# A change to a kernel

A Trainium2 kernel in raw Bass. Each change is traced through the code before it is run; then its result is given, and at the end why.

## The inputs

From the reference program:

~~~python
D_MODEL = 1024
BATCH = 1
SEQ = 256
DEPTH = 1
CHUNK = 64
EPS = 1e-6
N_BRANCH = 2
CONV_DIM = D_MODEL
CONV_WIDTH = 3
SSM_EXPAND = 2
D_SSM = SSM_EXPAND * D_MODEL
SSM_HEAD_DIM = 64
SSM_HEADS = D_SSM // SSM_HEAD_DIM
SSM_GROUPS = 8
SSM_STATE = 128
SSM_CONV_WIDTH = 4
SSM_CONV_DIM = D_SSM + 2 * SSM_GROUPS * SSM_STATE
DT_MIN = 1e-3
DT_MAX = 1e-1
D_FF = 4 * D_MODEL
N_MOD = 6
HEAD_DIM = 64
FOX_HEADS = 8
DIFF_HEADS = 4
FOX_WIDTH = FOX_HEADS * HEAD_DIM
DIFF_WIDTH = DIFF_HEADS * 2 * HEAD_DIM
MIX_WIDTH = FOX_WIDTH + DIFF_WIDTH
IN_WIDTH = 3 * FOX_WIDTH + FOX_HEADS + 3 * DIFF_WIDTH
D_FF_2 = ((8 * D_MODEL // 3 + 255) // 256) * 256
BLOCK_Q = 128
_drawn_inputs = setup_inputs
def setup_inputs(seed=0):
    out = dict(first_inputs(seed))
    for name, value in second_inputs(seed + 1).items():
        if name != "x":
            out[name + "_2"] = value
    return out
def setup_inputs(seed=0):
    import zlib
    import numpy as np
    out = dict(_drawn_inputs(seed))
    spreads = {}
    factors = {'ssm_conv_b': 8.0,
     'd_skip': 7.037,
     'ssm_norm_w': 3.275,
     'ln1_g_2': 8.0,
     'ln2_g_2': 8.0,
     'b_f_2': 8.0,
     'fox_qk_g_2': 8.0,
     'diff_qk_g_2': 8.0,
     'diff_lam_2': 3.197,
     'diff_norm_g_2': 26.428}
    for name, (base, spread) in spreads.items():
        noise = np.random.default_rng([zlib.crc32(name.encode()), seed]).standard_normal(out[name].shape)
        drawn = base * np.exp(spread * noise) if base else spread * noise
        out[name] = __import__('jax').numpy.asarray(drawn.astype(out[name].dtype))
    for name, factor in factors.items():
        out[name] = (out[name] * factor).astype(out[name].dtype)
    return out
~~~

## The kernel

This version passes the check below. Parts that the changes do not touch are left out, as marked.

~~~python
from contextlib import ExitStack
import numpy as np
import concourse.bass as bass
from concourse import mybir
F32 = mybir.dt.float32
F32R = mybir.dt.float32r
I32 = mybir.dt.int32
ALU = mybir.AluOpType
ACT = mybir.ActivationFunctionType
AX_X = mybir.AxisListType.X
P = 128
T = 256
TT = T // P
D = 1024
KB = D // P
CW = 256
NB = CW // P
DSSM = 2 * D
HEADS = 32
GROUPS = 8
HD = 64
DFF1 = 4 * D
DFF2 = 2816
EPS = 1e-6
NEG = -1.0e30
LAM_INIT = 0.2
NRAW, NHL, NACC, NF = 3, 3, 3, 4
U1, YC, YS, MG, U2, HID, U3, MX, U4, HID2 = 0, 8, 16, 32, 40, 48, 80, 88, 96, 104
class Step:
    def __init__(self, kind, j, src, kts, cols, act, kt0=0, k=0, nk=1):
        self.kind, self.j, self.src, self.kts, self.cols = kind, j, src, kts, cols
        self.act, self.kt0, self.k, self.nk = act, kt0, k, nk
        self.tokens_out = kind in ("dt", "fv", "dv", "fg")
        self.last = k == nk - 1
        self.g = None
def plan(a):
    steps = []
    def add(kind, j, w, r0, rows, c0, cols, act, kt0=0, k=0, nk=1):
        steps.append(Step(kind, j, w[r0:r0 + rows, c0:c0 + cols], rows // P, cols, act, kt0, k, nk))
    w_in = a["w_in"][0]
    GL, CB, CC, CX, Z, XBC = 0, 2 * D, 3 * D, 4 * D, 5 * D, 5 * D + DSSM
    DT = XBC + DSSM + 2 * GROUPS * P
# ... lines 43 to 66 left out
    for kind, j, c0 in (("dq", 0, 1544), ("dq", 1, 1800), ("dk", 0, 2056), ("dk", 1, 2312),
                        ("dv", 0, 2568), ("dv", 1, 2824), ("fg", 0, 1536), ("fq", 0, 0), ("fk", 0, 512),
                        ("fq", 1, 256), ("fk", 1, 768), ("fv", 0, 1024), ("fv", 1, 1280)):
# ... lines 70 to 87 left out
def build(nc, a, out):
    steps = plan(a)
    NS = len(steps)
    first = {}
    for n, s in enumerate(steps):
        first.setdefault((s.kind, s.j, s.k), n)
    start_of = {}
    for n, s in enumerate(steps):
        start_of.setdefault(s.kind, n)
    QK_ORDER = [(s.kind, s.j) for s in steps if s.kind in ("dq", "dk", "fq", "fk")]
    X0, C0, Z0, I0 = (start_of[k] for k in ("xbc", "cc", "z", "dq"))
    SCAN0 = C0 + 1
    NADA = 6 * D // CW
    ada_after = {}
    n_ada = 8
    for n in range(2, NS, 2):
        if n_ada < 2 * NADA:
            if n_ada == NADA and n < 38:
                continue
            ada_after[n] = n_ada
            n_ada += 1
    MOD1_AT, MOD2_AT = 36, max(ada_after) + 2
    stream = [("step", 0), ("step", 1)] + [("ada", n) for n in range(8)]
    for n in range(2, NS):
        stream.append(("step", n))
        if n - 2 in ada_after:
            stream.append(("ada", ada_after[n - 2]))
    for n in sorted(ada_after):
        if ("ada", ada_after[n]) not in stream:
            stream.append(("ada", ada_after[n]))
    raw_at = {item: r for r, item in enumerate(stream)}
    with ExitStack() as ctx, ExitStack() as programs:
        def sb(name, shape, dt=F32, stack=ctx):
            return stack.enter_context(nc.sbuf_tensor(name, shape, dt))
        sems = {}
        class Sems:
            def __call__(self, name):
                if name not in sems:
                    sems[name] = ctx.enter_context(nc.semaphore(name))
                return sems[name]
        S = Sems()
        raw = sb("raw", [P, NRAW, KB, CW])
# ... lines 130 to 135 left out
        cact = sb("cact", [P, 16])
        mod = sb("mod", [P, 96])
# ... lines 138 to 140 left out
        ones = sb("ones", [P, P])
# ... lines 142 to 146 left out
        eps = sb("eps", [P, 1])
        fr = sb("fr", [P, NF, T])
        stg = sb("stg", [P, 2, T + 3])
        cv = sb("cv", [P, 2, T])
        cct = sb("cct", [P, 2, T])
        gt = sb("gt", [P, 2, T])
        sq = sb("sq", [P, 4, T])
        rt = sb("rt", [P, 2, T])
        rb = sb("rb", [P, 2, T])
        seg = sb("seg", [P, 2, 3 * P])
        ex = sb("ex", [P, 2, 3 * P])
        sc = sb("sc", [P, 2, 3 * P])
        nmx = sb("nmx", [P, 2, 2])
        rs = sb("rs", [P, 2, 2])
        rr = sb("rr", [P, 2, 2])
        dtr = cct[:, :, :].rearrange("p a b -> p (a b)")[:, 0:6 * TT * HEADS]\
            .rearrange("p (a b) -> p a b", b=TT * HEADS)
        dt_sb = sb("dt_sb", [P, TT, HEADS])
        dta = sb("dta", [P, TT, HEADS])
        nac = sb("nac", [P, TT, HEADS])
        hb = sb("hb", [P, 3, HEADS])
        nega = sb("nega", [P, HEADS])
        dsk = sb("dsk", [P, HEADS // 2])
        bf = sb("bf", [P, 8])
# ... lines 171 to 198 left out
        acc = [ctx.enter_context(nc.psum_tensor(f"acc{i}", [P, 512], F32)) for i in range(NACC)]
        M0, M1, M2, M3, M4 = (ctx.enter_context(nc.psum_tensor(f"m{i}", [P, 512], F32)) for i in range(5))
        c_cols, ln_cols, ada_b = par[:, 0, 0:16], par[:, 0, 16:32], par[:, 0, 32:128]
        conv_w, norm_w, final_w = par[:, 1, 0:24], par[:, 1, 24:40], par[:, 1, 40:48]
        ln2_cols, ssm_b, qk_gain, dn_gain = par[:, 1, 48:64], par[:, 1, 64:96], par[:, 1, 96:100], par[:, 1, 100:101]
        ssm_w = par[:, 2, :]
        SH = [mod[:, 0:8], mod[:, 24:32], None, mod[:, 48:56], mod[:, 72:80]]
        SCL = [mod[:, 8:16], mod[:, 32:40], None, mod[:, 56:64], mod[:, 80:88]]
        GATE = [mod[:, 16:24], mod[:, 40:48], mod[:, 64:72], mod[:, 88:96]]
        LN = [ln_cols[:, 0:8], ln_cols[:, 8:16], None, ln2_cols[:, 0:8], ln2_cols[:, 8:16]]
        NORM_U = [U1, U2, None, U3, U4]
        NEG_LAM = small[:, 0:1]
        def dest(i):
            for base, hi, lo, n0 in ((HID2, hidh, hidl, 0), (U4, uh, ul, 0), (MX, mxh, mxl, None), (U3, uh, ul, 0),
                                     (HID, hidh, hidl, 0), (U2, uh, ul, 0), (MG, ych, ycl, 0), (YS, ysh, ysl, 0),
                                     (YC, ych, ycl, 0), (U1, uh, ul, 0)):
                if i >= base:
                    b = i - base
                    if n0 is None:
                        b = (b + 4) % 8
                    return hi[:, b, :], lo[:, b, :]
        def operands(base):
            return {U1: (uh, ul), YC: (ych, ycl), YS: (ysh, ysl), MG: (ych, ycl), U2: (uh, ul), HID: (hidh, hidl),
                    U3: (uh, ul), MX: (mxh, mxl), U4: (uh, ul), HID2: (hidh, hidl)}[base]
        def raw_of(item, s=None):
            slot = raw_at[item] % NRAW
            return raw[:, slot, 0:s.kts, 0:s.cols] if s else raw[:, slot, :, :]
        def wait_raw(eng, item):
            r = raw_at[item]
            eng.wait_ge(S(f"raw_in{r % NRAW}"), 16 * (r // NRAW + 1))
        rows = seg[:, :, :].rearrange("p a (b c) -> p (a b) c", c=P)
        N_PAR, N_VEC = 18, 5
        N_CONST = 20
        def drained(s, nb):
            i = NB * s.j + nb
            if s.kind in ("dq", "dk", "fq", "fk"):
                return "qk_raw", NB * QK_ORDER.index((s.kind, s.j)) + nb + 1
            return {
                "dt": ("dt_z", nb + 1), "fg": ("fg_z", nb + 1), "xbc": ("cv_init", i + 1), "cc": ("cc_out", i + 1),
                "cx": ("cx_in", i + 1), "cb": ("f_ready", YC + i + 1), "gc": ("gate", i + 1), "gs": ("gate", 9 + i),
                "co": ("gate_used", i + 1), "so": ("gate_used", 9 + i), "z": ("sz_done", i + 1),
                "wo": ("x_ready", KB + i + 1), "dn": ("x_ready", 2 * KB + i + 1), "o2": ("x_ready", 4 * KB + i + 1),
                "d2": ("x_ready", 5 * KB + i + 1), "up": ("relu", i + 1), "gt": ("silu_g", i + 1),
                "u2": ("f_ready", HID2 + i + 1), "dv": ("v_out", i + 1), "fv": ("v_out", 5 + i),
            }[s.kind]
        def product_of(w):
            if not 0 <= w < 16 or (w < 8 and w % 2 == 0):
                return None
            return w // 2 if w < 8 else w - 4
# ... lines 248 to 250 left out
        def wait_step(eng, n):
            if steps[n].last:
                eng.wait_ge(S("acc_ready"), steps[n].g + NB)
            else:
                eng.wait_ge(S("part_done"), unfinished[n + 1])
        def row_loads():
            st = rows
            def vec(name, n):
                ap = a[name]
                return ap[0].rearrange("(b f) -> b f", f=P) if len(ap.shape) == 2 else ap.rearrange("(b f) -> b f", f=P)
            return [
                (st[0:8, 0, :], vec("c", 8)), (st[8:16, 0, :], vec("c_2", 8)),
                (st[16:24, 0, :], vec("ln1", 8)), (st[24:32, 0, :], vec("ln2", 8)),
                (st[32:80, 0, :], vec("b_ada", 48)), (st[80:128, 0, :], vec("b_ada_2", 48)),
                (st[0:24, 1, :], a["conv_w"][0].rearrange("k (b f) -> (k b) f", f=P)),
                (st[24:40, 1, :], vec("ssm_norm_w", 16)), (st[40:48, 1, :], vec("final_norm", 8)),
                (st[48:56, 1, :], vec("ln1_g_2", 8)), (st[56:64, 1, :], vec("ln2_g_2", 8)),
                (st[64:96, 1, :], vec("ssm_conv_b", 32)),
                (st[96:98, 1, 0:HD], a["fox_qk_g_2"][0]), (st[96:98, 1, HD:P], a["fox_qk_g_2"][0]),
                (st[98:100, 1, 0:HD], a["diff_qk_g_2"][0]), (st[98:100, 1, HD:P], a["diff_qk_g_2"][0]),
                (st[100:101, 1, :], a["diff_norm_g_2"]),
                (st[:, 2, :], a["ssm_conv_w"][0].rearrange("k (b f) -> (k b) f", f=P)),
            ]
        def row_vectors():
            return [(hb[:, 0, :], a["dt_bias"].to_broadcast([P, HEADS])), (hb[:, 1, :], a["a_log"].to_broadcast([P, HEADS])),
                    (hb[:, 2, :], a["d_skip"].to_broadcast([P, HEADS])), (bf[:, :], a["b_f_2"].to_broadcast([P, 8])),
                    (lamw[:, :, :].rearrange("p a b -> p (a b)"),
                     a["diff_lam_2"].rearrange("o a b -> o (a b)").to_broadcast([P, 4 * HD]))]
        block = programs.enter_context(nc.Block())
        @block.sync
        def _(sp):
            x_tok = xdt[:, :, 0:D]
            sp.dma_start(x_tok, a["x"][0].rearrange("(a p) d -> p a d", p=P)).then_inc(S("x_in"), 16)
            sp.wait_ge(S("par_zero"), 1)
            for dst, src in row_loads():
                sp.dma_start(dst, src).then_inc(S("par_in"), 16)
            for r, item in enumerate(stream):
                if r == 1:
                    for dst, src in row_vectors():
                        sp.dma_start(dst, src).then_inc(S("vec_in"), 16)
                if r >= NRAW:
                    kind, n = stream[r - NRAW]
                    if kind == "step":
                        sp.wait_ge(S("lo_ready"), n + 1)
                    else:
                        sp.wait_ge(S("ada_used"), n + 1)
                kind, n = item
                if kind == "step":
                    s = steps[n]
                    dst, src = raw_of(item, s), s.src
                else:
                    w, c = (a["w_ada"][0], n) if n < NADA else (a["w_ada_2"][0], n - NADA)
                    dst, src = raw_of(item), w[:, c * CW:(c + 1) * CW]
                sp.dma_start(dst, src.rearrange("(k p) n -> p k n", p=P)).then_inc(S(f"raw_in{r % NRAW}"), 16)
            for b in range(KB):
                sp.wait_ge(S("out_ready"), b + 1)
                sp.dma_start(out[0].rearrange("(a p) d -> p a d", p=P)[:, :, b * P:(b + 1) * P],
                             outb[:, :, b * P:(b + 1) * P]).then_inc(S("out_done"), 16)
            sp.wait_ge(S("out_done"), 16 * KB)
        @block.gpsimd
        def _(pool):
            pool.memset(rows[:, 0:3, :], 0.0).then_inc(S("par_zero"), 1)
            pool.memset(ident[:, :], 0.0).then_inc(S("pc"), 1)
            pool.memset(ones[:, :], 1.0).then_inc(S("pc"), 1)
            pool.memset(blk64[:, :], 0.0).then_inc(S("pc"), 1)
            pool.memset(tri[:, :], 1.0).then_inc(S("pc"), 1)
# ... lines 317 to 342 left out
            def lo_part(i):
                hi, lo = dest(i)
                pool.wait_ge(S("act_hi"), i + 1)
                pool.tensor_tensor(lo, fr[:, i % NF, :], hi.bitcast(F32), ALU.subtract).then_inc(S("act_lo"), 1)
# ... lines 347 to 381 left out
                if s.kind == "o2" and s.j == 0:
                    for i in range(MX, U4):
                        lo_part(i)
                if s.kind == "gt" and s.j == 0:
                    for i in range(U4, HID2):
                        lo_part(i)
                if s.kind == "u2":
                    for nb in range(NB):
                        lo_part(HID2 + NB * s.j + nb)
        @block.scalar
        def _(act):
            def split_hi(n):
                s = steps[n]
                wait_raw(act, ("step", n))
                if n >= NHL:
                    wait_step(act, n - NHL)
                act.activation(w_hi[:, n % NHL, 0:s.kts, 0:s.cols], raw_of(("step", n), s), ACT.Copy)\
                   .then_inc(S("hi_ready"), 1)
            def hi_part(i, shift=None):
                hi, _ = dest(i)
                x = fr[:, i % NF, :]
                act.wait_ge(S("f_ready"), i + 1)
                if shift is None:
                    act.activation(hi, x, ACT.Copy).then_inc(S("act_hi"), 1)
                else:
                    act.activation(hi, x, ACT.Identity, bias=shift)
                    act.activation(x, x, ACT.Identity, bias=shift).then_inc(S("act_hi"), 1)
            def x_square(i):
                act.wait_ge(S("x_ready"), i + 1)
                if i >= 4:
                    act.wait_ge(S("xsum_done"), i - 3)
                act.activation(sq[:, i % 4, :], xT[:, i % KB, :], ACT.Square).then_inc(S("xsq"), 1)
            def x_root(n):
                act.wait_ge(S("xsum_done"), KB * (n + 1))
                act.activation(rt[:, 0, :], M4[:, 0:T], ACT.Sqrt, bias=eps[:, :], scale=1.0 / D)\
                   .then_inc(S("xroot"), 1)
            def x_norm(n):
                x_root(n)
                if NORM_U[n] is not None:
                    for b in range(KB):
                        hi_part(NORM_U[n] + b, SH[n][:, b:b + 1])
            chain = [0]
            def link(ins):
                chain[0] += 1
                ins.then_inc(S("act_chain"), 1)
                act.wait_ge(S("act_chain"), chain[0])
            def log1p_exp_parts(w, z, k):
                act.wait_ge(S(("dt_z", "fg_z")[k]), NB)
                link(act.activation(w[:, 0, :], z, ACT.Abs))
                act.activation(w[:, 1, :], w[:, 0, :], ACT.Exp, scale=-1.0).then_inc(S("sp_e"), 1)
                act.wait_ge(S("sp_w"), k + 1)
                act.activation(w[:, 3, :], w[:, 2, :], ACT.Ln).then_inc(S("sp_ln"), 1)
            act.wait_ge(S("pc"), N_CONST)
            act.wait_ge(S("par_done"), 1)
            act.activation(cact[:, :], c_cols, ACT.Silu).then_inc(S("cact"), 1)
            for i in range(KB):
                x_square(i)
            split_hi(0)
            split_hi(1)
            act.wait_ge(S("vec_in"), 16 * N_VEC)
            act.activation(nega[:, :], hb[:, 1, :], ACT.Exp).then_inc(S("nega"), 1)
            act.wait_ge(S("lam_dots"), 1)
            act.activation(small[:, 4:6], small[:, 2:4], ACT.Exp).then_inc(S("lam_exp"), 1)
            x_norm(0)
            def attn_tick(m):
                if m < 16:
                    b = m % 2
                    act.wait_ge(S("mx_done"), m + 1)
                    if m >= 2:
                        if product_of(m - 2) is None:
                            act.wait_ge(S("p_done"), m)
                        else:
                            act.wait_ge(S("tr_done"), product_of(m - 2) + 1)
                    act.activation(ex[:, b, 0:P], seg[:, b, 0:P], ACT.Exp, bias=nmx[:, b, 0:1],
                                   accum_out=rs[:, b, 0:1])
                    act.activation(ex[:, b, P:3 * P], seg[:, b, P:3 * P], ACT.Exp, bias=nmx[:, b, 1:2],
                                   accum_out=rs[:, b, 1:2]).then_inc(S("ex_done"), 1)
                c = product_of(m - 2)
                if c is not None:
                    act.wait_ge(S("tr_done"), c + 1)
                    if c >= 2:
                        act.wait_ge(S("pv_done"), c - 1)
                    act.activation(sc[:, c % 2, :], M3[:, 0:3 * P], ACT.Copy).then_inc(S("pt_done"), 1)
                c = product_of(m - 4)
                if c is not None and c < 4:
                    act.wait_ge(S("o_copied"), c + 1)
                    act.activation(sq[:, 0, :], cv[:, c % 2, :], ACT.Square).then_inc(S("osq"), 1)
                c = product_of(m - 5)
                if c is not None and c < 4:
                    act.wait_ge(S("osum"), c + 1)
                    if c:
                        act.wait_ge(S("f_ready"), MX + c)
# ... lines 474 to 480 left out
            def out_copy(b):
                act.wait_ge(S("otr_done"), b + 1)
                act.activation(outb[:, :, b * P:(b + 1) * P], (M3, M4)[b % 2][:, 0:T].rearrange("p (a c) -> p a c", c=P),
                               ACT.Copy).then_inc(S("out_ready"), 1)
            jq = 0
            for n in range(NS):
# ... lines 487 to 494 left out
                for nb in range(NB):
# ... lines 496 to 546 left out
                    if s.kind in ("fv", "dv"):
                        o = (4 * (s.kind == "dv")) * P + s.j * CW
                        act.activation(v[:, nb, o:o + CW], ps, ACT.Copy).then_inc(free, 1)
                    prev = steps[n - 1].kind if n else ""
                    if nb == 0 and prev in ("dq", "dk", "fq", "fk"):
# ... lines 552 to 557 left out
                    if X0 <= n and NB * (n - X0) + nb - 1 in range(32):
# ... lines 559 to 561 left out
                        act.wait_ge(S("conv_done"), i + 1)
                        act.activation(dst, cv[:, i % 2, :], ACT.Silu).then_inc(S("silu_done"), 1)
                    if s.kind == "cb":
                        hi_part(YC + NB * s.j + nb)
# ... lines 566 to 570 left out
                        hi_part(HID2 + NB * s.j + nb)
                    for kind, norm in (("wo", 1), ("dn", 2), ("o2", 4)):
                        if s.kind == kind and s.last:
                            x_square(KB * norm + NB * s.j + nb)
                    q = NB * (n - SCAN0) + nb
                    if 0 <= q < HEADS:
                        if q % 4 == 0:
                            g = q // 4
                            act.wait_ge(S("scores"), g + 1)
                            if g >= 2:
                                act.wait_ge(S("mul_done"), 4 * (g - 1))
                            act.activation(sc[:, g % 2, :], M3[:, 0:3 * P], ACT.Copy).then_inc(S("sc_done"), 1)
                        act.wait_ge(S("seg_done"), q + 1)
                        if q >= 2:
                            act.wait_ge(S("y_done"), q - 1)
                        act.activation(ex[:, q % 2, :], seg[:, q % 2, :], ACT.Exp).then_inc(S("exp_done"), 1)
                    if n >= I0 + 7 and NB * (n - I0 - 7) + nb < 12:
                        attn_tick(NB * (n - I0 - 7) + nb)
                if s.kind == "dt":
# ... lines 590 to 617 left out
        def _(pe):
            free = {}
            def take(bank):
                if bank in free:
                    pe.wait_ge(S(free[bank][0]), free[bank][1])
# ... lines 623 to 628 left out
            for b in range(KB):
                name, bank = (("M1", M1), ("M2", M2), ("M3", M3))[b % 3]
                take(name)
                for t in range(TT):
                    ins = pe.transpose(bank[:, t * P:(t + 1) * P], xdt[:, t, b * P:(b + 1) * P], ident[:, :])
                ins.then_inc(S("xt_done"), 1)
                free[name] = ("x_ready", b + 1)
            def x_sum(i):
                b = i % KB
                if b == 0:
                    take("M4")
                pe.wait_ge(S("xsq"), i + 1)
                pe.matmul(M4[:, 0:T], ones[:, :], sq[:, i % 4, :], start=(b == 0), stop=(b == KB - 1))\
                  .then_inc(S("xsum_done"), 1)
                if b == KB - 1:
                    free["M4"] = ("xroot", i // KB + 1)
            for i in range(KB):
                x_sum(i)
            def ada(n):
                if n == 8:
                    pe.wait_ge(S("mod_done"), 1)
                if n == NADA:
                    pe.wait_ge(S("mod_done"), 2)
                wait_raw(pe, ("ada", n))
                w = raw_of(("ada", n))
                cc = 8 * (n >= NADA)
                for nb in range(NB):
                    col = NB * n + nb
                    for k in range(KB):
                        ins = pe.matmul(M0[:, col:col + 1], w[:, k, nb * P:(nb + 1) * P], cact[:, cc + k:cc + k + 1],
                                        start=(k == 0), stop=(k == KB - 1))
                ins.then_inc(S("ada_used"), 1)
            pe.wait_ge(S("cact"), 1)
            for n in range(8):
                ada(n)
            def product(n, nb):
                s = steps[n]
                g = s.g + nb
                H, L = operands(s.act)
                out_ = acc[g % NACC]
                if nb == 0:
                    pe.wait_ge(S("lo_ready"), n + 1)
                if s.k == 0 and g >= NACC:
                    name, value = drained(*block_of[g - NACC])
                    pe.wait_ge(S(name), value)
                for kt in range(s.kts):
                    need = U4 if s.act == MX else s.act + s.kt0 + kt + 1
                    if need > seen[0]:
                        pe.wait_ge(S("act_lo"), need)
                        seen[0] = need
                    x_hi, x_lo = H[:, s.kt0 + kt, :], L[:, s.kt0 + kt, :]
                    wh, wl = w_hi[:, n % NHL, kt, 0:s.cols], w_lo[:, n % NHL, kt, 0:s.cols]
                    if s.tokens_out:
                        o = out_[:, 0:s.cols]
                        x_hi, x_lo = x_hi[:, nb * P:(nb + 1) * P], x_lo[:, nb * P:(nb + 1) * P]
                        pairs = ((x_hi, wh), (x_hi, wl), (x_lo, wh))
                    else:
                        o = out_[:, 0:T]
                        wh, wl = wh[:, nb * P:(nb + 1) * P], wl[:, nb * P:(nb + 1) * P]
                        pairs = ((wh, x_hi), (wh, x_lo), (wl, x_hi))
                    for i, (l, r) in enumerate(pairs):
                        ins = pe.matmul(o, l, r, start=(s.k == 0 and kt == 0 and i == 0),
                                        stop=(s.last and kt == s.kts - 1 and i == 2))
                if s.last:
                    ins.then_inc(S("acc_ready"), 1)
                elif nb == NB - 1:
                    ins.then_inc(S("part_done"), 1)
            seen = [0]
            block_of = [(s_, nb_) for s_ in steps if s_.k == 0 for nb_ in range(NB)]
            def scan_slot(q):
                if q % 4 == 0 and q < HEADS:
# ... lines 700 to 703 left out
                    B, C = bct[:, g, :], bct[:, GROUPS + g, :]
                    pe.matmul(M3[:, 0:T], B[:, 0:P], C, start=True, stop=True)
                    pe.matmul(M3[:, T:T + P], B[:, P:T], C[:, P:T], start=True, stop=True).then_inc(S("scores"), 1)
                    free["M3"] = ("sc_done", g + 1)
                if q < HEADS:
# ... lines 709 to 712 left out
                    pe.matmul(bank[:, P:T], dta[:, 1, q:q + 1].to_broadcast([P, P]), tri[:, 0:P], start=False,
                              stop=True).then_inc(S("bc_done"), 1)
                h = q - 2
                if 0 <= h < HEADS:
# ... lines 717 to 722 left out
                    pe.matmul(M4[o:o + HD, P:T], xdt[:, 1, h * HD:(h + 1) * HD], ex[:, h % 2, T:T + P], start=False,
                              stop=True).then_inc(S("y_done"), 1)
                    if h % 2:
                        free["M4"] = ("yadd_done", h // 2 + 1)
            def x_transpose(i):
                bank = ("M3", "M4")[i % 2]
                pe.wait_ge(S("silu_done"), 16 + i + 1)
                take(bank)
                b = (M3, M4)[i % 2]
                for t in range(TT):
                    ins = pe.transpose(b[:, t * P:(t + 1) * P], xs[:, i, t * P:(t + 1) * P], ident[:, :])
                ins.then_inc(S("xs_t"), 1)
                free[bank] = ("xdt_done", i + 1)
            def attn_tick(m):
                if m < 16:
# ... lines 738 to 751 left out
                    pe.matmul(bank[:, 0:P], q[:, 0:P], k[:, 0:P], start=True, stop=True)
                    pe.matmul(bank[:, P:3 * P], q[:, P:T], k, start=True, stop=True).then_inc(S("s_done"), 1)
                    if m >= 8:
                        f = m - 8
# ... lines 756 to 759 left out
                        pe.matmul(M0[:, P:T], lf[:, 1, f:f + 1].to_broadcast([P, P]), tri[:, 0:P], start=False,
                                  stop=True).then_inc(S("fbc_done"), 1)
                        free["M0"] = ("nb_done", f + 1)
                c = product_of(m - 2)
# ... lines 764 to 789 left out
                if c is not None and c < 4:
                    pe.wait_ge(S("osq"), c + 1)
                    take("M0")
                    pe.matmul(M0[:, 0:T], ones[:, :], sq[:, 0, :], start=True, stop=True).then_inc(S("osum"), 1)
                    free["M0"] = ("oroot", c + 1)
            def out_transpose(b):
                bank = ("M3", "M4")[b % 2]
                take(bank)
                pe.wait_ge(S("x_ready"), 5 * KB + b + 1)
                t_ = (M3, M4)[b % 2]
                for t in range(TT):
                    ins = pe.transpose(t_[:, t * P:(t + 1) * P], xT[:, b, t * P:(t + 1) * P], ident[:, :])
                ins.then_inc(S("otr_done"), 1)
                free[bank] = ("out_ready", b + 1)
            free["M0"] = ("mod_done", 3)
            jq = 0
            for n in range(NS):
                s = steps[n]
                for nb in range(NB):
                    product(n, nb)
                    if n == X0 + 2 and nb == 0:
                        pe.wait_ge(S("dta_done"), 1)
                        take("M3")
                        for t in range(TT):
                            o = M3[:, t * HEADS:(t + 1) * HEADS]
                            if t:
                                pe.matmul(o, ones[:, :], dta[:, 0, :], start=True, stop=False)
                            ins = pe.matmul(o, tri[:, 0:P], dta[:, t, :], start=(t == 0), stop=True)
                        ins.then_inc(S("ac_done"), 1)
                        free["M3"] = ("nac_done", 1)
                    slot = NB * (n - X0) + nb
# ... lines 821 to 829 left out
                    if nb == 0 and n and steps[n - 1].kind in ("dq", "dk", "fq", "fk"):
# ... lines 831 to 834 left out
                        jq += 1
                        ins.then_inc(S("qsum_done"), 1)
                        free["M0"] = ("qroot", jq)
                    if n >= I0 + 7 and NB * (n - I0 - 7) + nb < 12:
# ... lines 839 to 841 left out
                    if s.kind == "fq" and s.j == 0 and nb == 1:
                        pe.wait_ge(S("lf_done"), 1)
                        take("M0")
                        for t in range(TT):
# ... lines 846 to 848 left out
                            ins = pe.matmul(o, tri[:, 0:P], lf[:, t, :], start=(t == 0), stop=True)
                        ins.then_inc(S("fc_done"), 1)
                        free["M0"] = ("fcum_done", 1)
                zs = n - Z0
                if 1 <= zs < 9:
                    take("M3")
                    pe.wait_ge(S("zsq"), NB * zs)
                    for i in range(NB):
                        ins = pe.matmul(M3[:, 0:T], ones[:, :], sq[:, 2 * (zs % 2) + i, :], start=(i == 0), stop=(i == 1))
                    ins.then_inc(S("zsum_done"), 1)
                    free["M3"] = ("zroot", zs)
                if n in ada_after:
                    ada(ada_after[n])
                if s.kind == "wo" and s.j == 3:
                    x_sum(2 * KB - 1)
                if s.kind == "dn" and s.j == 3 and s.last:
                    x_sum(3 * KB - 2)
                    x_sum(3 * KB - 1)
                    for b in range(KB):
                        x_sum(3 * KB + b)
                if s.kind == "fv" and s.j == 1:
                    for m in range(12, 21):
# ... lines 871 to 876 left out
        def _(dve):
            chain = [0]
            def link(ins):
                chain[0] += 1
                ins.then_inc(S("dve_chain"), 1)
                dve.wait_ge(S("dve_chain"), chain[0])
            def split_lo(n):
                s = steps[n]
                dve.wait_ge(S("hi_ready"), n + 1)
                hi, lo = (w[:, n % NHL, 0:s.kts, 0:s.cols] for w in (w_hi, w_lo))
                dve.tensor_tensor(lo, raw_of(("step", n), s), hi.bitcast(F32), ALU.subtract).then_inc(S("lo_ready"), 1)
            def f_slot(i):
                if i >= NF:
                    dve.wait_ge(S("act_lo"), i - NF + 1)
                return fr[:, i % NF, :]
            def take_mod(n, c0, c1):
                dve.wait_ge(S("ada_used"), c1 // NB)
                dve.tensor_tensor(mod[:, c0:c1], M0[:, c0:c1], ada_b[:, c0:c1], ALU.add).then_inc(S("mod_done"), 1)
            def make_gain(n):
                link(dve.scalar_tensor_tensor(gain[:, n, :], SCL[n], 1.0, LN[n], ALU.add, ALU.mult))
            def x_norm(n):
                dve.wait_ge(S("xroot"), n + 1)
                link(dve.reciprocal(rb[:, 0, :], rt[:, 0, :]))
                for b in range(KB):
                    if NORM_U[n] is None:
                        dve.scalar_tensor_tensor(xT[:, b, :], xT[:, b, :], final_w[:, b:b + 1], rb[:, 0, :], ALU.mult,
                                                 ALU.mult).then_inc(S("x_ready"), 1)
                    else:
                        i = NORM_U[n] + b
                        dve.scalar_tensor_tensor(f_slot(i), xT[:, b, :], gain[:, n, b:b + 1], rb[:, 0, :], ALU.mult,
                                                 ALU.mult).then_inc(S("f_ready"), 1)
            def softplus(w, z, k, sign):
                dve.wait_ge(S("sp_e"), k + 1)
                link(dve.tensor_scalar(w[:, 2, :], w[:, 1, :], 1.0, None, ALU.add))
                dve.tensor_scalar(w[:, 4, :], w[:, 2, :], -1.0, None, ALU.add).then_inc(S("sp_w"), 1)
                dve.wait_ge(S("sp_w"), k + 1)
                link(dve.tensor_tensor(w[:, 4, :], w[:, 1, :], w[:, 4, :], ALU.subtract))
                link(dve.reciprocal(w[:, 0, :], w[:, 2, :]))
                link(dve.tensor_tensor(w[:, 4, :], w[:, 4, :], w[:, 0, :], ALU.mult))
                dve.wait_ge(S("sp_ln"), k + 1)
                link(dve.tensor_tensor(w[:, 4, :], w[:, 4, :], w[:, 3, :], ALU.add))
                link(dve.tensor_scalar(w[:, 0, :], z, sign, 0.0, ALU.mult, ALU.max))
                link(dve.tensor_tensor(w[:, 4, :], w[:, 4, :], w[:, 0, :], ALU.add))
            dve.wait_ge(S("pc"), N_CONST)
            dve.wait_ge(S("par_t"), 3)
            for i, bank in enumerate((M1, M2, M3)):
                ins = dve.tensor_copy(par[:, i, :], bank[:, 0:P])
            ins.then_inc(S("par_done"), 1)
            for b in range(KB):
                dve.wait_ge(S("xt_done"), b + 1)
                dve.tensor_copy(xT[:, b, :], (M1, M2, M3)[b % 3][:, 0:T]).then_inc(S("x_ready"), 1)
            dve.wait_ge(S("vec_in"), 16 * N_VEC)
            link(dve.tensor_tensor(lamw[:, 0, :], lamw[:, 0, :], lamw[:, 1, :], ALU.mult))
            link(dve.tensor_tensor(lamw[:, 2, :], lamw[:, 2, :], lamw[:, 3, :], ALU.mult))
            dve.tensor_reduce(small[:, 2:3], lamw[:, 0, :], AX_X, ALU.add)
            dve.tensor_reduce(small[:, 3:4], lamw[:, 2, :], AX_X, ALU.add).then_inc(S("lam_dots"), 1)
            split_lo(0)
            split_lo(1)
            dve.wait_ge(S("par_done"), 1)
            link(dve.tensor_scalar(small[:, 6:7], qk_gain[:, 0:1], HD ** -0.5, None, ALU.mult))
            link(dve.tensor_scalar(small[:, 7:8], qk_gain[:, 2:3], HD ** -0.5, None, ALU.mult))
            link(dve.tensor_scalar(small[:, 8:9], dn_gain, 1.0 - LAM_INIT, None, ALU.mult))
            dve.wait_ge(S("lam_exp"), 1)
            link(dve.tensor_tensor(small[:, 1:2], small[:, 5:6], small[:, 4:5], ALU.subtract))
            link(dve.tensor_scalar(small[:, 0:1], small[:, 1:2], -LAM_INIT, None, ALU.add))
            for half in range(2):
                link(dve.tensor_copy(dsk[half * HD:(half + 1) * HD, :], hb[half * HD:(half + 1) * HD, 2, half:HEADS:2]))
            dve.wait_ge(S("nega"), 1)
            link(dve.tensor_scalar(nega[:, :], nega[:, :], -1.0, None, ALU.mult))
            take_mod(0, 0, 16)
            dve.wait_ge(S("mod_done"), 1)
            make_gain(0)
            x_norm(0)
            def seg_slot(q):
                if q < HEADS:
                    bank = (M1, M2)[q % 2]
                    dve.wait_ge(S("bc_done"), q + 1)
                    if q >= 2:
                        dve.wait_ge(S("exp_done"), q - 1)
# ... lines 956 to 959 left out
                if q >= 3 and q % 2:
                    p = (q - 3) // 2
                    dve.wait_ge(S("y_done"), 2 * p + 2)
                    dve.scalar_tensor_tensor(xs[:, p, :], xs[:, p, :], dsk[:, p:p + 1], M4[:, 0:T], ALU.mult,
                                             ALU.add).then_inc(S("yadd_done"), 1)
            def attn_tick(m):
# ... lines 966 to 988 left out
                if m < 16:
                    b = m % 2
                    bank = (M1, M2)[b]
                    L = seg[:, b, :]
# ... lines 993 to 1007 left out
                    dve.tensor_reduce(nmx[:, b, 0:1], L[:, 0:P], AX_X, ALU.max, negate=True)
                    dve.tensor_reduce(nmx[:, b, 1:2], L[:, P:3 * P], AX_X, ALU.max, negate=True).then_inc(S("mx_done"), 1)
                c = product_of(m - 4)
                if c is not None and c < 4:
                    dve.wait_ge(S("pv_done"), c + 1)
                    dve.tensor_copy(cv[:, c % 2, :], M4[:, 0:T]).then_inc(S("o_copied"), 1)
                if c is not None and c >= 4 and c % 2:
                    dve.wait_ge(S("pv_done"), c + 1)
                    dve.tensor_copy(f_slot(MX + 4 + (c - 4) // 2), M4[:, 0:T]).then_inc(S("f_ready"), 1)
            def link_l(ins, m):
                ins.then_inc(S("l_done"), 1)
                dve.wait_ge(S("l_done"), m + 1)
            jq = 0
            for n in range(NS):
                s = steps[n]
                if n + 2 < NS:
                    split_lo(n + 2)
                if n == MOD1_AT:
                    take_mod(1, 16, 48)
                    dve.wait_ge(S("mod_done"), 2)
                    make_gain(1)
                if n == MOD2_AT:
                    take_mod(2, 48, 96)
                    dve.wait_ge(S("mod_done"), 3)
                    make_gain(3)
                    make_gain(4)
                for nb in range(NB):
                    bank = acc[(s.g + nb) % NACC]
                    ps, free = bank[:, 0:T], S(drained(s, nb)[0])
                    ready = lambda: dve.wait_ge(S("acc_ready"), s.g + nb + 1)
                    if s.kind == "dt":
                        ready()
                        dve.tensor_tensor(dtr[:, 0, nb * HEADS:(nb + 1) * HEADS], bank[:, 0:HEADS], hb[:, 0, :],
                                          ALU.add).then_inc(free, 1)
                    if s.kind == "fg":
                        ready()
                        dve.tensor_tensor(dtr[:, 0, nb * 8:(nb + 1) * 8], bank[:, 0:8], bf[:, :], ALU.add).then_inc(free, 1)
                    if s.kind == "xbc":
# ... lines 1046 to 1049 left out
                        for tap in (2, 1, 0):
# ... lines 1051 to 1053 left out
                            if tap:
                                link(ins)
                        ins.then_inc(S("conv_done"), 1)
                    slot = NB * (n - X0) + nb
                    if 18 <= slot < 34:
# ... lines 1059 to 1126 left out
                    if s.kind == "fq" and s.j == 0 and nb == 1:
                        dve.wait_ge(S("fc_done"), 1)
                        dve.tensor_copy(fcum[:, :, :].rearrange("p a b -> p (a b)"), M0[:, 0:16]).then_inc(S("fcum_done"), 1)
                    if n == X0 + 2 and nb == 0:
                        dve.wait_ge(S("ac_done"), 1)
# ... lines 1132 to 1142 left out
                                      ALU.mult).then_inc(S("lf_done"), 1)
                zs = n - Z0
                if 2 <= zs < 10:
                    dve.wait_ge(S("zroot"), zs - 1)
                    link(dve.reciprocal(rb[:, 0, :], rt[:, 0, :]))
                    for nb in range(NB):
                        b = NB * (zs - 2) + nb
                        dve.scalar_tensor_tensor(f_slot(YS + b), xs[:, b, :], norm_w[:, b:b + 1], rb[:, 0, :], ALU.mult,
                                                 ALU.mult).then_inc(S("f_ready"), 1)
                if s.kind == "wo" and s.j == 3:
                    x_norm(1)
                if s.kind == "dn" and s.j == 3 and s.last:
                    x_norm(2)
                    x_norm(3)
                if s.kind == "fv" and s.j == 1:
                    for m in range(12, 21):
                        attn_tick(m)
                if s.kind == "o2" and s.j == 3:
                    x_norm(4)
_INS = ["x", "c", "w_ada", "b_ada", "ln1", "ln2", "w_in", "conv_w", "ssm_conv_w", "ssm_conv_b", "dt_bias", "a_log",
# ... lines 1163 to 1165 left out
def kernel(**inputs):
# ... lines 1167 to 1172 left out
    for name in _INS:
        x = _np.ascontiguousarray(inputs[name])
        arrays[f"in_{name}"] = x
        args[name] = nc.dram_tensor(f"in_{name}", x.shape, _mybir.dt.from_np(x.dtype), kind="ExternalInput").ap()
    out = nc.dram_tensor("out", (1, T, D), F32, kind="ExternalOutput").ap()
# ... lines 1178 to 1181 left out
~~~

## The check

Each version is built for the chip and then run in the instruction-level simulator with its race detector on. The run must end, and the outputs must be finite and agree with the reference within bounds. A version can fail by a data race, a semaphore race, a deadlock, NaN or inf, wrong values, a read of memory that it has not written, or a refusal by the build. The simulator fills memory that was never written with NaN and refuses most reads of bytes that still belong to an earlier tile.

## Change 1, to the kernel above

~~~diff
--- before.py
+++ after.py
@@ -97,25 +97,19 @@
     QK_ORDER = [(s.kind, s.j) for s in steps if s.kind in ("dq", "dk", "fq", "fk")]
     X0, C0, Z0, I0 = (start_of[k] for k in ("xbc", "cc", "z", "dq"))
     SCAN0 = C0 + 1
-    NADA = 6 * D // CW
-    ada_after = {}
-    n_ada = 8
-    for n in range(2, NS, 2):
-        if n_ada < 2 * NADA:
-            if n_ada == NADA and n < 38:
-                continue
-            ada_after[n] = n_ada
-            n_ada += 1
-    MOD1_AT, MOD2_AT = 36, max(ada_after) + 2
-    stream = [("step", 0), ("step", 1)] + [("ada", n) for n in range(8)]
+    NA0 = 2 * D // CW
+    NCOL = 12 * KB - NB * NA0
+    XCOL = 2 * KB
+    col_step = [1 + m if m < XCOL else SCAN0 + 17 + m - XCOL for m in range(NCOL)]
+    col_at = {n: m for m, n in enumerate(col_step)}
+    MOD1_AT, MOD2_AT, MOD3_AT = (col_step[c - NB * NA0 - 1] + 4 for c in (48, 64, 96))
+    stream = [("step", 0), ("step", 1)] + [("ada", n) for n in range(NA0)]
     for n in range(2, NS):
         stream.append(("step", n))
-        if n - 2 in ada_after:
-            stream.append(("ada", ada_after[n - 2]))
-    for n in sorted(ada_after):
-        if ("ada", ada_after[n]) not in stream:
-            stream.append(("ada", ada_after[n]))
-    raw_at = {item: r for r, item in enumerate(stream)}
+        if n - 4 in col_at:
+            stream.append(("col", col_at[n - 4]))
+    raw_stream = [item for item in stream if item[0] != "col"]
+    raw_at = {item: r for r, item in enumerate(raw_stream)}
     with ExitStack() as ctx, ExitStack() as programs:
         def sb(name, shape, dt=F32, stack=ctx):
             return stack.enter_context(nc.sbuf_tensor(name, shape, dt))
@@ -153,9 +147,10 @@
         sq = sb("sq", [P, 4, T])
         rt = sb("rt", [P, 2, T])
         rb = sb("rb", [P, 2, T])
-        seg = sb("seg", [P, 2, 3 * P])
-        ex = sb("ex", [P, 2, 3 * P])
-        sc = sb("sc", [P, 2, 3 * P])
+        maps = sb("maps", [P, 3 * 2 * 3 * P])
+        seg, ex, sc = (maps[:, i * 6 * P:(i + 1) * 6 * P].rearrange("p (a b) -> p a b", b=3 * P) for i in range(3))
+        colw = maps[:, 0:2 * KB * P].rearrange("p (s k c) -> p s k c", s=2, c=P)
+        cols = maps[:, 2 * KB * P:(2 * KB + 2) * P].rearrange("p (s c) -> p s c", c=P)
         nmx = sb("nmx", [P, 2, 2])
         rs = sb("rs", [P, 2, 2])
         rr = sb("rr", [P, 2, 2])
@@ -208,6 +203,8 @@
         LN = [ln_cols[:, 0:8], ln_cols[:, 8:16], None, ln2_cols[:, 0:8], ln2_cols[:, 8:16]]
         NORM_U = [U1, U2, None, U3, U4]
         NEG_LAM = small[:, 0:1]
+        def mod_bank(col):
+            return M0 if col < NB * NA0 + XCOL else M1
         def dest(i):
             for base, hi, lo, n0 in ((HID2, hidh, hidl, 0), (U4, uh, ul, 0), (MX, mxh, mxl, None), (U3, uh, ul, 0),
                                      (HID, hidh, hidl, 0), (U2, uh, ul, 0), (MG, ych, ycl, 0), (YS, ysh, ysl, 0),
@@ -284,23 +281,34 @@
             sp.wait_ge(S("par_zero"), 1)
             for dst, src in row_loads():
                 sp.dma_start(dst, src).then_inc(S("par_in"), 16)
-            for r, item in enumerate(stream):
+            for item in stream:
+                kind, n = item
+                if kind == "col":
+                    if n == 0:
+                        sp.wait_ge(S("par_done"), 1)
+                    elif n == XCOL:
+                        sp.wait_ge(S("y_done"), HEADS)
+                    if n >= 2:
+                        sp.wait_ge(S("col_sum"), n - 1)
+                    w, c = (a["w_ada"][0], n + NB * NA0) if n + NB * NA0 < 48 else (a["w_ada_2"][0], n + NB * NA0 - 48)
+                    sp.dma_start(colw[:, n % 2, :, :], w[:, c * P:(c + 1) * P].rearrange("(k p) n -> p k n", p=P))\
+                      .then_inc(S(f"col_in{n % 2}"), 16)
+                    continue
+                r = raw_at[item]
                 if r == 1:
                     for dst, src in row_vectors():
                         sp.dma_start(dst, src).then_inc(S("vec_in"), 16)
                 if r >= NRAW:
-                    kind, n = stream[r - NRAW]
-                    if kind == "step":
-                        sp.wait_ge(S("lo_ready"), n + 1)
+                    before, b = raw_stream[r - NRAW]
+                    if before == "step":
+                        sp.wait_ge(S("lo_ready"), b + 1)
                     else:
-                        sp.wait_ge(S("ada_used"), n + 1)
-                kind, n = item
+                        sp.wait_ge(S("ada_used"), b + 1)
                 if kind == "step":
                     s = steps[n]
                     dst, src = raw_of(item, s), s.src
                 else:
-                    w, c = (a["w_ada"][0], n) if n < NADA else (a["w_ada_2"][0], n - NADA)
-                    dst, src = raw_of(item), w[:, c * CW:(c + 1) * CW]
+                    dst, src = raw_of(item), a["w_ada"][0][:, n * CW:(n + 1) * CW]
                 sp.dma_start(dst, src.rearrange("(k p) n -> p k n", p=P)).then_inc(S(f"raw_in{r % NRAW}"), 16)
             for b in range(KB):
                 sp.wait_ge(S("out_ready"), b + 1)
@@ -388,6 +396,14 @@
                 if s.kind == "u2":
                     for nb in range(NB):
                         lo_part(HID2 + NB * s.j + nb)
+                if n in col_at:
+                    m = col_at[n]
+                    cc = 8 * (m + NB * NA0 >= 48)
+                    pool.wait_ge(S("cact"), 1)
+                    pool.wait_ge(S(f"col_in{m % 2}"), 16 * (m // 2 + 1))
+                    pool.tensor_tensor(colw[:, m % 2, :, :], colw[:, m % 2, :, :],
+                                       cact[:, cc:cc + KB].unsqueeze(2).to_broadcast([P, KB, P]), ALU.mult)\
+                        .then_inc(S("col_mul"), 1)
         @block.scalar
         def _(act):
             def split_hi(n):
@@ -645,21 +661,21 @@
             for i in range(KB):
                 x_sum(i)
             def ada(n):
-                if n == 8:
-                    pe.wait_ge(S("mod_done"), 1)
-                if n == NADA:
-                    pe.wait_ge(S("mod_done"), 2)
                 wait_raw(pe, ("ada", n))
                 w = raw_of(("ada", n))
-                cc = 8 * (n >= NADA)
                 for nb in range(NB):
                     col = NB * n + nb
                     for k in range(KB):
-                        ins = pe.matmul(M0[:, col:col + 1], w[:, k, nb * P:(nb + 1) * P], cact[:, cc + k:cc + k + 1],
+                        ins = pe.matmul(M0[:, col:col + 1], w[:, k, nb * P:(nb + 1) * P], cact[:, k:k + 1],
                                         start=(k == 0), stop=(k == KB - 1))
                 ins.then_inc(S("ada_used"), 1)
+            def ada_column(m):
+                col = m + NB * NA0
+                pe.wait_ge(S("col_sum"), m + 1)
+                pe.matmul(mod_bank(col)[:, col:col + 1], cols[:, m % 2, :], ones[:, 0:1], start=True, stop=True)\
+                  .then_inc(S("col_used"), 1)
             pe.wait_ge(S("cact"), 1)
-            for n in range(8):
+            for n in range(NA0):
                 ada(n)
             def product(n, nb):
                 s = steps[n]
@@ -801,7 +817,7 @@
                     ins = pe.transpose(t_[:, t * P:(t + 1) * P], xT[:, b, t * P:(t + 1) * P], ident[:, :])
                 ins.then_inc(S("otr_done"), 1)
                 free[bank] = ("out_ready", b + 1)
-            free["M0"] = ("mod_done", 3)
+            free["M0"] = ("mod_done", 2)
             jq = 0
             for n in range(NS):
                 s = steps[n]
@@ -857,8 +873,8 @@
                         ins = pe.matmul(M3[:, 0:T], ones[:, :], sq[:, 2 * (zs % 2) + i, :], start=(i == 0), stop=(i == 1))
                     ins.then_inc(S("zsum_done"), 1)
                     free["M3"] = ("zroot", zs)
-                if n in ada_after:
-                    ada(ada_after[n])
+                if n - 2 in col_at:
+                    ada_column(col_at[n - 2])
                 if s.kind == "wo" and s.j == 3:
                     x_sum(2 * KB - 1)
                 if s.kind == "dn" and s.j == 3 and s.last:
@@ -889,9 +905,13 @@
                 if i >= NF:
                     dve.wait_ge(S("act_lo"), i - NF + 1)
                 return fr[:, i % NF, :]
-            def take_mod(n, c0, c1):
-                dve.wait_ge(S("ada_used"), c1 // NB)
-                dve.tensor_tensor(mod[:, c0:c1], M0[:, c0:c1], ada_b[:, c0:c1], ALU.add).then_inc(S("mod_done"), 1)
+            def take_mod(c0, c1):
+                if c1 <= NB * NA0:
+                    dve.wait_ge(S("ada_used"), NA0)
+                else:
+                    dve.wait_ge(S("col_used"), c1 - NB * NA0)
+                dve.tensor_tensor(mod[:, c0:c1], mod_bank(c0)[:, c0:c1], ada_b[:, c0:c1], ALU.add)\
+                   .then_inc(S("mod_done"), 1)
             def make_gain(n):
                 link(dve.scalar_tensor_tensor(gain[:, n, :], SCL[n], 1.0, LN[n], ALU.add, ALU.mult))
             def x_norm(n):
@@ -943,7 +963,7 @@
                 link(dve.tensor_copy(dsk[half * HD:(half + 1) * HD, :], hb[half * HD:(half + 1) * HD, 2, half:HEADS:2]))
             dve.wait_ge(S("nega"), 1)
             link(dve.tensor_scalar(nega[:, :], nega[:, :], -1.0, None, ALU.mult))
-            take_mod(0, 0, 16)
+            take_mod(0, NB * NA0)
             dve.wait_ge(S("mod_done"), 1)
             make_gain(0)
             x_norm(0)
@@ -1023,13 +1043,17 @@
                 if n + 2 < NS:
                     split_lo(n + 2)
                 if n == MOD1_AT:
-                    take_mod(1, 16, 48)
-                    dve.wait_ge(S("mod_done"), 2)
+                    take_mod(NB * NA0, NB * NA0 + XCOL)
+                    take_mod(NB * NA0 + XCOL, 48)
+                    dve.wait_ge(S("mod_done"), 3)
                     make_gain(1)
                 if n == MOD2_AT:
-                    take_mod(2, 48, 96)
-                    dve.wait_ge(S("mod_done"), 3)
+                    take_mod(48, 64)
+                    dve.wait_ge(S("mod_done"), 4)
                     make_gain(3)
+                if n == MOD3_AT:
+                    take_mod(64, 96)
+                    dve.wait_ge(S("mod_done"), 5)
                     make_gain(4)
                 for nb in range(NB):
                     bank = acc[(s.g + nb) % NACC]
@@ -1149,6 +1173,13 @@
                         b = NB * (zs - 2) + nb
                         dve.scalar_tensor_tensor(f_slot(YS + b), xs[:, b, :], norm_w[:, b:b + 1], rb[:, 0, :], ALU.mult,
                                                  ALU.mult).then_inc(S("f_ready"), 1)
+                if n - 1 in col_at:
+                    m = col_at[n - 1]
+                    dve.wait_ge(S("col_mul"), m + 1)
+                    if m >= 2:
+                        dve.wait_ge(S("col_used"), m - 1)
+                    dve.tensor_reduce(cols[:, m % 2, :], colw[:, m % 2, :, :].rearrange("p k c -> p c k"), AX_X,
+                                      ALU.add).then_inc(S("col_sum"), 1)
                 if s.kind == "wo" and s.j == 3:
                     x_norm(1)
                 if s.kind == "dn" and s.j == 3 and s.last:
~~~

### Trace

1. The hunks in order.
 - Schedule: `ada_after` goes. `col_step`, `col_at` and three `MOD*_AT` come, and `stream` carries "col" items outside `raw_at`.
 - Buffers: `seg`, `ex`, `sc` become views of one `maps` [P,2304]. `colw` covers elements 0:2048 (two slots of 1024), `cols` covers 2048:2304 (two slots of 128).
 - `mod_bank`: columns below 32 in M0, the rest in M1.
 - sync: column DMAs, semaphores `col_in0/1`, waits on `par_done`, `y_done`, `col_sum`.
 - gpsimd: in-place multiply of `colw` by `cact`, increments `col_mul`.
 - tensor: `ada` shortened and its two `mod_done` waits removed; `ada_column` writes one PSUM column, increments `col_used`; `free["M0"]` becomes ("mod_done", 2).
 - vector: `take_mod` by bank, three MOD points, and a `tensor_reduce` into `cols` that increments `col_sum`.

2. Numbers. NB*NA0 = 2*8 = 16, NCOL = 96-16 = 80, XCOL = 16. Part of `plan` is left out, but the block counts in `drained` and the bases fix the step counts: dt 1, xbc 16, cc, cx, cb 4 each, gc and gs 4 each, z 8, co 4, so 4*2 (a raw slot holds only 8 k-tiles), wo 4, up 16, dn 4*4. That is 93, so I0 is 93 if all of these precede "dq". With dt at step 0, X0 = 1, C0 = 17, SCAN0 = 18; this fits the slot range 18..33, which ends at n = X0+16. Columns m = 0..15 sit at steps 1..16 and m = 16..79 at steps 35..98. MOD1_AT = 50+4 = 54, MOD2_AT = 66+4 = 70, MOD3_AT = 98+4 = 102.

3. Are the modulation values ready for their uses? GATE[0] is first used at "wo" (step 57 by the count), after 54. Columns 48..63 are needed by `x_norm(3)` after step 92, after 70. Columns 64..95 are needed at "o2" (step 106), after 102. In time.

4. Can the sync queue deadlock? The load of step n waits for `lo_ready` of step n-3, which the vector queue issues in iteration n-5. Column m is queued behind step col_step+4, so it sees iteration col_step-1. It also waits `col_sum >= m-1`, the reduction of column m-2, done at the end of iteration col_step-1. gpsimd needs it in iteration col_step, the vector reduction in col_step+1, the matmul in col_step+2. Vector iteration n needs raw step n+2, which queues behind the column of step n-3, which waits on iteration n-4. No cycle on the printed lines. For m = 16, `y_done` 32 is reached by tensor iteration SCAN0+16 = 34, which needs only raw steps already queued ahead. Clear.

5. Slot reuse. The DMA of column m into `colw[m%2]` waits for the reduction of m-2. The reduction into `cols[m%2]` waits `col_used >= m-1`, the matmul of m-2. `col_in` values 16*(m//2+1) have one transfer in flight per semaphore, because the next waits on `col_sum`. `cact` is awaited on gpsimd. These chains close. The [P,KB,P] operands with a broadcast are SBUF fp32, and the matmul output is 128 rows by one column. No illegal operand appears.

6. First-phase overlap: is `sc[:, 0, :]` (1536:1920), written by scalar for q = 0, ordered after column 15, whose `colw` slot 1 is 1024:2048? Column 15 is read by the reduction at the end of vector iteration 17. Scalar waits `scores` 1. That matmul follows `product(18,0)`, which needs `lo_ready` 19 (iteration 16), and M3, last freed by `xdt_done`, which must come before that reduction. Lines of `scan_slot` are left out, and no printed wait carries the reduction's completion there. This stays open as a possible race. `ex` is safer: it waits `seg_done`, issued by vector after the reduction.

7. The removed block: `if n == NADA: pe.wait_ge(S("mod_done"), 2)` kept the tensor engine out of the bank while vector copied it. What replaces it in M1? At n = 54 vector runs `take_mod(32, 48)`, reading M1[:,32:48] after `col_used >= 32`. Column m = 32 (col 48) sits at step 51, is reduced in vector iteration 52, and is written by the tensor engine in iteration 53. Column 33 (col 49) sits at step 52, is reduced in vector iteration 53, and is written in tensor iteration 54.
 `ada_column(32)` waits only `col_sum` 33, and `ada_column(33)` only `col_sum` 34. Both increments are issued on the vector queue before the `take_mod` of iteration 54. `take_mod` does not wait for `col_used` 33 or 34. So the writes of M1 columns 48 and 49 and the vector read of M1 columns 32..47 are unordered, in one bank on the same partitions. The Trainium skill's PSUM page says a tensor-engine write and a vector read in one bank and quadrant at once raise a collision even at disjoint columns, and that it must be guarded by bank, not by address. The first ordered column is m = 34, whose reduction comes after the read.

8. The same at n = 70: `take_mod(48, 64)` waits `col_used` 48, while columns 48 and 49 of the count are released by iterations 68 and 69. Unordered again.

9. The end of the run: M1 also serves attention. `attn_tick(m)` starts at n = I0+7 = 100, with `bank = (M1, M2)[b]` on vector and `bank[:, 0:P]`, `bank[:, P:3 * P]` with start=True on tensor. Tick 0 therefore writes M1[:,0:384] in tensor iteration 100. Modulation columns 64..94 are still in M1 then, since `take_mod(64, 96)` comes at vector iteration 102. Lines 738 to 751 could hold a `take`, but no printed line sets `free["M1"]` for the modulation columns, and the vector queue handles its own ticks before 102, so a wait for `mod_done` 5 there would hang.
 In addition, `ada_column(79)` writes M1[:,95:96] at the end of tensor iteration 100, waiting only for `col_sum` 80 from iteration 99. Vector reads the scores of tick 0 from the same columns in iteration 100. That is a true overlap with nothing between, beside the overwritten gates.

10. Does first use of M0 for `qsum` hold? `free["M0"]` waits `mod_done` 2, the copy of columns 16..31 at n = 54, and no column is written to M0 after m = 15. `take_mod(0,16)` precedes `col_sum` 1 on the vector queue, and `ada_column(0)` waits on it. Both closed.

11. Weighing: the M1 conflict at n = 54 does not rest on left-out lines and is met before the one at 70 and the attention overlap at 100. The overlap of step 6 would come earlier still and is of the same kind. Wrong modulation values would follow from step 9 only if the run got that far. The forecast is a data race, a PSUM bank conflict in M1 between the column matmuls and `take_mod`, with the attention scores in the same bank as the second.

Verdict before the run: it fails with a data race (chance of passing: 5 in 100).

### Result

The version failed with a data race.

~~~text
RaceCondition: Single-core race (core 0)
WRITE(maps) without proper synchronization with prior op READ(maps) which is DVE instruction #195, but this WRITE is only synchronized with DVE instructions through #193.
Prior Instruction I-11799 : DVE TensorReduce wait:S[col_used]>=14 out=[dt.float32@maps_set+2176:[[2304, 128], [1, 128]]] in=[dt.float32@maps_set+1024:[[2304, 128], [1, 128], [128, 8]]] op=AluOpType.add axis=AxisListType.X  update:S[col_sum]++1
Current Instruction I-1577 : ACT Activation wait:S[scores]>=1 out=[dt.float32@maps_set+1536:[[2304, 128], [1, 384]]] in=[dt.float32@m3_set:[[512, 128], [1, 384]], 0, 1, 0] func=ActivationFunctionType.Copy  update:S[sc_done]++1
~~~

## Trying a fix

Step 6's open race is this one: `sc` slot 0, written from `maps`+1536, overlaps `colw` slot 1, which `tensor_reduce` of column 15 reads. ACT needs `col_sum` at `XCOL`. The M1 faults of steps 7, 8 and 9 are mended by `mod_done` waits and earlier columns.

~~~diff
--- before.py
+++ after.py
@@ -101,7 +101,7 @@
     NCOL = 12 * KB - NB * NA0
     XCOL = 2 * KB
-    col_step = [1 + m if m < XCOL else SCAN0 + 17 + m - XCOL for m in range(NCOL)]
+    col_step = [1 + m if m < XCOL else SCAN0 + 16 + m - XCOL for m in range(NCOL)]
     col_at = {n: m for m, n in enumerate(col_step)}
-    MOD1_AT, MOD2_AT, MOD3_AT = (col_step[c - NB * NA0 - 1] + 4 for c in (48, 64, 96))
+    MOD1_AT, MOD2_AT, MOD3_AT = (col_step[c - NB * NA0 - 1] + 3 for c in (48, 64, 96))
     stream = [("step", 0), ("step", 1)] + [("ada", n) for n in range(NA0)]
     for n in range(2, NS):
@@ -593,4 +593,6 @@
                         if q % 4 == 0:
                             g = q // 4
+                            if g == 0:
+                                act.wait_ge(S("col_sum"), XCOL)
                             act.wait_ge(S("scores"), g + 1)
                             if g >= 2:
@@ -673,4 +675,6 @@
                 col = m + NB * NA0
                 pe.wait_ge(S("col_sum"), m + 1)
+                if col in (48, 64):
+                    pe.wait_ge(S("mod_done"), 3 if col == 48 else 4)
                 pe.matmul(mod_bank(col)[:, col:col + 1], cols[:, m % 2, :], ones[:, 0:1], start=True, stop=True)\
                   .then_inc(S("col_used"), 1)
@@ -852,4 +856,6 @@
                         ins.then_inc(S("qsum_done"), 1)
                         free["M0"] = ("qroot", jq)
+                    if n == I0 + 7 and nb == 0:
+                        pe.wait_ge(S("mod_done"), 5)
                     if n >= I0 + 7 and NB * (n - I0 - 7) + nb < 12:
                         attn_tick(NB * (n - I0 - 7) + nb)
~~~

ACT now waits for the reduction of column 15, issued in vector iteration 17, before writing `sc`. The last column is written in tensor iteration 99 and copied at the top of vector iteration 100, before tick 0 takes M1. The waits point only to earlier work on the printed lines. The remaining risk is a deadlock through left-out pool lines, since column 16 now waits for `y_done` in pool iteration 34. A pass is likelier than not. Chance of passing: 73 in 100.

The patched version passed the check.

The run confirms that the patched version passes; it was not run on a chip. The patch cures the fault: `col_sum` at `XCOL` is the reduction's own completion, so the order added there is no more than needed. The M1 hunks were not tested alone and are not proven. They make the tensor engine wait for three vector copies and so give up that overlap. The `col_sum` wait could also stand before the first `scores` matmul; that was not run.

## Why change 1 failed

The rule is the Trainium skill's, from its architecture overview: engines run independently, and unsynchronised access to the same memory is a real hazard. In the earlier kernel `seg`, `ex` and `sc` were separate tensors that held no ada weights, so this write met no such reader. A chip could sum overwritten elements and get wrong modulation values (not run).

The trace in hindsight. The final ranking rested on a different cause: step 11 put the M1 conflict of step 7 at the head. Step 6 had the reported pair, but left it "open as a possible race" since `scan_slot` lines are left out. The message settles that doubt.

The M1 conflict of step 7 follows from the printed lines, but no run shows it. In the patched version `ada_column` waits for `mod_done` before columns 48 and 64, and the tensor engine waits for `mod_done` 5 before tick 0, so the pairs of steps 7 to 9 are ordered.

To carry over. When buffers of different phases are merged into one allocation, take each engine's last accesses of the old phase and each first write of the new one, by element range, and find what orders the former before the latter.
